# A change to a kernel

A Trainium2 kernel in raw Bass. Each change is traced through the code before it is run; then its result is given, and at the end why.

## The inputs

From the reference program:

~~~python
D_MODEL = 1024
BATCH = 1
SEQ = 1024
DEPTH = 1
GRID_W = 64
CTX_LEN = 256
D_MIX = D_MODEL
D_MLSTM = D_MIX // 2
D_CONV = D_MIX - D_MLSTM
M_HEADS = 4
V_DIM = D_MLSTM // M_HEADS
QK_DIM = V_DIM // 2
D_QK = M_HEADS * QK_DIM
N_GATES = 4 * M_HEADS
CHUNK = 128
CONV_WIDTH = 31
N_EXPERTS = 64
TOP_K = 8
D_EXPERT = D_MODEL // 4
D_SHARED = D_EXPERT
ROUTE_SCALE = 2.5
EXPERT_BLOCK = 128
EPS = 1e-6
IN_SPLITS = (D_QK, 2 * D_QK, 2 * D_QK + D_MLSTM, 2 * D_QK + 2 * D_MLSTM,
             2 * D_QK + 2 * D_MLSTM + N_GATES, 2 * D_QK + 2 * D_MLSTM + N_GATES + D_CONV)
D_IN = 2 * D_QK + 2 * D_MLSTM + N_GATES + 2 * D_CONV
CHUNK_2 = 64
LEFT_CHUNKS = 8
BAND = LEFT_CHUNKS + 1
ATTN_HEADS = 8
HEAD_DIM = 64
D_ATTN = ATTN_HEADS * HEAD_DIM
MAX_REL = 256
REL_FUTURE = CHUNK_2 - 1
N_REL = REL_FUTURE + MAX_REL + 1
D_SSM = D_MODEL // 2
SSM_GROUP = 16
SSM_GROUPS = D_SSM // SSM_GROUP
SSM_STATE = 64
STEP_MIN = 0.001
STEP_MAX = 0.1
N_BRANCH = 2
N_GROUPS = 4
TOP_K_2 = 2
def setup_inputs(seed=0):
    out = dict(first_inputs(seed))
    for name, value in second_inputs(seed + 1).items():
        if name != "x":
            out[name + "_2"] = value
    return out
def setup_inputs(seed=0):
    import zlib
    import numpy as np
    out = dict(_drawn_inputs(seed))
    spreads = {}
    factors = {'conv_ln_b': 2.819,
     'mix_norm_gain_2': 3.657,
     'b_gate_2': 8.0,
     'q_gain_2': 8.0,
     'k_gain_2': 5.985,
     'rel_bias_2': 5.44,
     'ssm_lambda_re_2': 64.0,
     'ssm_log_step_2': 18.887,
     'ssm_b_re_2': 31.728,
     'ssm_b_im_2': 24.624,
     'ssm_c_re_2': 28.848,
     'ssm_c_im_2': 24.952,
     'b_glu_2': 23.275,
     'group_bias_2': 46.705,
     'expert_bias_2': 33.413,
     'ssm_lambda_im_2': 6.289,
     'ffn_norm_gain_2': 4.721}
    for name, (base, spread) in spreads.items():
        noise = np.random.default_rng([zlib.crc32(name.encode()), seed]).standard_normal(out[name].shape)
        drawn = base * np.exp(spread * noise) if base else spread * noise
        out[name] = jnp.asarray(drawn.astype(out[name].dtype))
    for name, factor in factors.items():
        out[name] = (out[name] * factor).astype(out[name].dtype)
    return out
~~~

## The kernel

This version passes the check below. Parts that the changes do not touch are left out, as marked.

~~~python
import math
from contextlib import ExitStack
import concourse.bass as bass
from concourse import mybir
F32 = mybir.dt.float32
F32R = mybir.dt.float32r
I32 = mybir.dt.int32
ACT = mybir.ActivationFunctionType
ALU = mybir.AluOpType
AX_X = mybir.AxisListType.X
P = 128
D = 1024
KD = D // P
T = 1024
NT = T // P
CTX = 256
NC = CTX // P
EPS = 1e-6
# ... lines 19 to 36 left out
    def __init__(self, nc, name):
        self.sem, self.n = nc.alloc_semaphore(name), 0
# ... lines 39 to 43 left out
    def link(self, eng, ins):
        self.then(ins)
        self.wait(eng)
# ... lines 47 to 50 left out
    s.nc, s.A, s.out = nc, A, out
# ... lines 52 to 54 left out
    s.ident = sb("ident", [P, P])
# ... lines 56 to 80 left out
def sem(s, name):
    s.sems.append(s.nc.alloc_semaphore(name))
    return s.sems[-1]
# ... lines 84 to 92 left out
    nc, A = s.nc, s.A
# ... lines 94 to 106 left out
        w_src = A["w_ada"][0].rearrange("(k p) (s n) -> s p k n", p=P, n=D)
# ... lines 108 to 203 left out
    def __init__(self, s, at, slots, products, part, gain_row):
        self.s, self.at, self.slots, self.products, self.part, self.gain_row = s, at, slots, products, part, gain_row
        self.product_ready, self.added = sem(s, "ada_product_ready"), sem(s, "ada_added")
        self.ada_in = [sem(s, f"ada_in{i}") for i in range(2)]
        self.rows_in, self.gain_in = sem(s, "ada_rows_in"), [sem(s, f"ada_gain_in{i}") for i in range(2)]
        self.ada_used, self.finished = sem(s, "ada_used"), sem(s, "ada_finished")
    def load(self, pool):
        A, s = self.s.A, self.s
# ... lines 212 to 245 left out
        to = self.part[:, j % 2, :]
# ... lines 247 to 266 left out
        section, half = 2 + j // 2, j % 2
# ... lines 268 to 288 left out
        summed, inverted, rooted = sem(s, f"{name}_summed"), sem(s, f"{name}_inverted"), sem(s, f"{name}_rooted")
# ... lines 290 to 373 left out
    nc, A = s.nc, s.A
# ... lines 375 to 381 left out
    first = {kind: min(i for i, p in enumerate(plan) if p[0] == kind) for kind in ("qk", "v", "kt", "gt", "o", "ga", "gb")}
# ... lines 383 to 385 left out
        weights, ring, w_ready = s.mixer_weights, s.mixer_weights.ring, s.mixer_weights.ready
# ... lines 387 to 559 left out
    def __init__(self, s):
        self.s = s
        room = s.hcT.rearrange("p k c -> p (k c)")
        self.V = {n: room[:, i * NCOL:(i + 1) * NCOL].rearrange("p (j d h) -> p j d h", j=STEPS, d=2) for i, n in enumerate(self.NAMES)}
        self.ET = room[0:NCOL, 1024:1024 + 3 * P].rearrange("p (c n) -> p c n", c=3)
        self.abs_ready, self.logs_ready, self.lf_ready = (sem(s, f"g_{x}") for x in ("abs_ready", "logs_ready", "lf_ready"))
        self.e_ready, self.e_max, self.scans_ready, self.mt_ready, self.exps_ready = (
            sem(s, f"g_{x}") for x in ("e_ready", "e_max", "scans_ready", "mt_ready", "exps_ready"))
# ... lines 568 to 571 left out
        for to, g0 in ((V["LI"], 0), (V["FG"], H1)):
# ... lines 573 to 585 left out
        c.link(act, act.activation(AB, AB, ACT.Exp, scale=-1.0))
        act.activation(AB, AB, ACT.Ln, bias=1.0).then_inc(self.logs_ready, 1)
# ... lines 588 to 592 left out
    def reduce(self, pool):
        pool.wait_ge(self.e_ready, 1)
        pool.partition_all_reduce(self.flat(self.s.EM), self.flat(self.s.E), P, bass.bass_isa.ReduceOp.max).then_inc(self.e_max, 1)
# ... lines 596 to 614 left out
        of = lambda i: bank[:, i * P:i * P + NCOL].rearrange("p (j d h) -> p j d h", j=STEPS, d=2)
# ... lines 616 to 645 left out
    def __init__(self, s):
        self.ring = s.nc.alloc_sbuf_tensor_at("w_ring", [P, 2, KD, 512], F32, offset=self.AT)
        self.w_in = s.A["w_in"][0].rearrange("(k p) n -> p k n", p=P)
        self.ready = {k: sem(s, f"w_{k}_in") for k in ("qk", "v", "gt", "o", "gab0", "gab1")}
    def load(self, sp, slot, c0, name, to=0, n=512):
        for k in range(0, KD, 4):
            sp.dma_start(self.ring[:, slot, k:k + 4, to:to + n], self.w_in[:, k:k + 4, c0:c0 + n]).then_inc(self.ready[name], 16)
# ... lines 653 to 674 left out
    s.E, s.EM, s.MX, s.EI, s.EN, s.WS, s.EA = (sb(n, [P, STEPS, 2, H1]) for n in ("E", "EM", "MX", "EI", "EN", "WS", "EA"))
# ... lines 676 to 680 left out
def stage_mlstm(s):
# ... lines 682 to 696 left out
    with ExitStack() as stack:
# ... lines 698 to 702 left out
        NM_high, NM_low = (sb(f"NM_{n}", [NCOL, P]) for n in ("high", "low"))
        NM4 = [sb(f"NM4_{n}", [NCOL, H1, P]) for n in ("high", "low")]
        R = lambda ap: ap.bitcast(F32R)
# ... lines 706 to 714 left out
        with nc.Block() as block:
# ... lines 716 to 841 left out
            def _(dve):
# ... lines 843 to 863 left out
                def mask(g):
                    d = pairs[P0 + 2 * g][1]
                    if g == 0:
                        dve.wait_ge(masks_set, 2)
                    dve.wait_ge(maxima_done, g + 1)
                    dve.tensor_tensor(decay[:, g % 2, :, :], s.bank[6].rearrange("p (h n) -> p h n", h=H1),
                                      neg_mask[:, d:d + 1, :].to_broadcast([P, H1, P]), ALU.add).then_inc(masked, 1)
# ... lines 871 to 878 left out
                for p, (j, d, k) in enumerate(pairs):
# ... lines 880 to 884 left out
                    if v >= 0:
# ... lines 886 to 894 left out
                        first = j < (bwd_tile(t) if not d else t + NC)
# ... lines 896 to 923 left out
def stage_mix(s):
# ... lines 925 to 927 left out
    half = lambda u, k: s.bank[4 + 2 * (u % 2) + k // 2][:, (k % 2) * 2 * P:(k % 2 + 1) * 2 * P]
# ... lines 929 to 975 left out
class OutNorm:
    LAG = 2
    def __init__(self, s, name, stack, src_T, src_low, w_src, x_src, gain, shift, rows_to, keep, router, src_high=None, post=None, bias_src=None, y=None):
        self.s, self.src_T, self.src_low, self.w_src, self.x_src = s, src_T, src_low, w_src, x_src
# ... lines 980 to 985 left out
        self.w, self.w_high = sb("w", [P, KD, D]), sb("w_high", [P, KD, D])
# ... lines 987 to 993 left out
        self.ss, self.sums = sb("ss", [P, NT]), sb("sums", [P, NT])
        self.post = None if post is None else s.gpost[:, post, :]
        new = lambda x: sem(s, f"{name}_{x}")
        self.w_in = [new(f"w_in{i}") for i in range(KD // 2)]
        self.b_in, self.x_in, self.w_cut, self.w_ready, self.src_cut = (new(x) for x in ("b_in", "x_in", "w_cut", "w_ready", "src_cut"))
        self.src_ready = [new(f"src_ready_{x}") for x in ("v", "p")]
        self.spread, self.gain_set, self.shift_set = (new(x) for x in ("spread", "gain_set", "shift_set"))
        self.done, self.moved, self.y_summed, self.y_inverted, self.y_rooted, self.y_scaled = (
            new(x) for x in ("done", "moved", "y_summed", "y_inverted", "y_rooted", "y_scaled"))
# ... lines 1003 to 1008 left out
    R = staticmethod(lambda ap: ap.bitcast(F32R))
# ... lines 1010 to 1040 left out
    def store(self, sp, t):
        self.wait_normed(sp, t)
        sp.dma_start(self.rows_to[t * P:(t + 1) * P, :], self.y[:, t % self.SLOTS, :]).then_inc(self.stored[t % self.SLOTS], 16)
    def products(self, pe, i, ks):
        R = self.R
        t, n = divmod(i, 2)
        to = self.s.bank[i % 4]
# ... lines 1048 to 1096 left out
        s, R = self.s, self.R
# ... lines 1098 to 1159 left out
    def take(self, dve, t):
        s = self.s
        for i in (2 * t, 2 * t + 1):
            dve.wait_ge(self.done, i + 1)
# ... lines 1164 to 1170 left out
    def inverse(self, dve, sums, summed, inverted, t):
        one = sums[:, t:t + 1]
        dve.wait_ge(summed, t + 1)
        self.s.dve_c.link(dve, dve.tensor_scalar(one, one, 1.0 / D, EPS, ALU.mult, ALU.add))
        dve.reciprocal(one, one).then_inc(inverted, 1)
    def norm(self, dve, t):
# ... lines 1177 to 1183 left out
        done = dve.scalar_tensor_tensor(self.whole(self.y[:, t % self.SLOTS, :]), self.split(s.x[:, t, :]), self.sums[:, t:t + 1],
                                        self.whole(self.gain_row[:, :]), ALU.mult, ALU.mult)
        if not self.shift:
            done.then_inc(self.normed[0], 1)
            return
        done.then_inc(self.scaled, 1)
        if t % 2 == 0:
            self.add_shift(dve, t)
    def vector(self, dve):
# ... lines 1193 to 1195 left out
        for k in range(0, KD, 2):
            self.src_part(dve, k)
            dve.wait_ge(self.w_cut, k // 2 + 1)
            dve.tensor_tensor(self.R(self.w_low[:, k:k + 2, :]), self.w[:, k:k + 2, :], self.w_high[:, k:k + 2, :], ALU.subtract).then_inc(self.w_ready, 1)
# ... lines 1200 to 1204 left out
        for t in range(NT + self.LAG + 3):
# ... lines 1206 to 1213 left out
            if t < NT and self.post is not None:
                dve.wait_ge(self.y_rooted, t + 1)
                y = self.y[:, t % self.SLOTS, :]
                dve.scalar_tensor_tensor(y, y, self.ss[:, t:t + 1], self.post, ALU.mult, ALU.mult).then_inc(self.y_scaled, 1)
# ... lines 1218 to 1243 left out
class Moe:
    def __init__(self, s, name, E, K, F, acc=None, second=None):
        self.name, self.E, self.K, self.F = name, E, K, F
        self.NB = T * K // P + E
        nc = s.nc
        self.rows = nc.dram_tensor(f"{name}_rows", (T, D), F32, kind="Internal").ap()
        self.acc = nc.dram_tensor(f"{name}_acc", (T, D), F32, kind="Internal").ap() if acc is None else acc
# ... lines 1251 to 1256 stand in the diff
        self.buffers = buffers
        self.raw_at = -(-s.nc.sbuf_base // 32) * 32
        self.raw = []
        self.gu_in = [sem(s, f"{self.name}_gu_in{r}") for r in range(self.RAW)]
        self.dn_in = [sem(s, f"{self.name}_dn_in{r}") for r in range(self.RAW)]
# ... lines 1262 to 1264 left out
    def add_slot(self, s, r):
        self.raw.append(self.buffers.enter_context(s.nc.sbuf_tensor(f"{self.name}_raw{r}", [P, 6144], F32)))
    def load_gate_up(self, sp, e, r):
        for part, src in zip((self.GATE, self.UP), self.sources):
            sp.dma_start(self.raw[r][:, part], src[bass.ds(e, 1), :, :].rearrange("o (p k) f -> p (o k f)", p=P)).then_inc(self.gu_in[r], 16)
    def load_down(self, sp, e, r):
        sp.dma_start(self.raw[r][:, self.DOWN].rearrange("p (k d) -> p k d", d=D),
                     self.sources[2][bass.ds(e, 1), :, :].rearrange("o (k p) d -> p (o k) d", p=P)).then_inc(self.dn_in[r], 16)
# ... lines 1273 to 1278 stand in the diff
        self.s, self.mo, E = s, mo, mo.E
        flat = s.x[:, 0, :]
        self.gate, self.mask = (flat[:, i * NT * E:(i + 1) * NT * E].rearrange("p (t e) -> p t e", e=E) for i in range(2))
        self.w_in, self.logits_done, self.scored = sem(s, "r_w_in"), sem(s, "r_logits_done"), sem(s, "r_scored")
        self.shared = Shared(s, mo)
    def hold(self, stack):
        E = self.mo.E
# ... lines 1286 to 1290 left out
    def load(self, sp):
        A = self.s.A
        sp.dma_start(self.w[:, :, :], A["w_router"][0].rearrange("(p k) e -> p k e", p=P)).then_inc(self.w_in, 16)
        sp.dma_start(self.b[:, :], A["b_router"][0:1, :].to_broadcast([P, self.mo.E])).then_inc(self.w_in, 16)
# ... lines 1295 to 1299 left out
        s, E = self.s, self.mo.E
# ... lines 1301 to 1308 left out
        s, E, H = self.s, self.mo.E, self.HALF
# ... lines 1310 to 1320 left out
        c.then(dve.match_replace(out=self.rest[:, t, :], in_to_replace=self.top[:, t, :], in_values=self.biased[:, t, :], imm_value=NEG))
# ... lines 1322 to 1341 left out
def stage_dispatch(s, mo, gate, mask, start, idx, row_w, side=None):
    nc = s.nc
    E, K, NB, name = mo.E, mo.K, mo.NB, mo.name
    with nc.sbuf_tensor(f"{name}_key", [P, NT, E], F32) as key, nc.sbuf_tensor(f"{name}_blocks", [P, E], F32) as blocks, \
            nc.sbuf_tensor(f"{name}_before", [P, NT + 1, E], F32) as before, nc.sbuf_tensor(f"{name}_ends", [P, E + 1], F32) as ends, \
            nc.sbuf_tensor(f"{name}_base", [P, E], F32) as base, nc.sbuf_tensor(f"{name}_keys", [P, NT, 8], F32) as keys, \
            nc.sbuf_tensor(f"{name}_dest", [P, NT, K], I32) as dest, nc.sbuf_tensor(f"{name}_pair", [P, NT, K, 3], F32) as pair, \
            nc.sbuf_tensor(f"{name}_hit", [P, E], F32) as hit, nc.sbuf_tensor(f"{name}_tok_i", [P, NT], I32) as tok_i, \
            nc.sbuf_tensor(f"{name}_empty_i", [P, P], I32) as empty_i, nc.sbuf_tensor(f"{name}_empty", [P, P, 3], F32) as empty, \
# ... lines 1351 to 1353 left out
        with nc.Block() as block:
# ... lines 1355 to 1377 left out
            def _(pe):
                pe.matmul(s.bank[0][:, 0:NT * E], s.tri_le[:, :], mask[:, :, :].rearrange("p t e -> p (t e)"), start=True, stop=True)
                pe.matmul(s.bank[1][:, 0:NT * E], s.ones[:, :], mask[:, :, :].rearrange("p t e -> p (t e)"), start=True, stop=True).then_inc(ranks_done, 1)
# ... lines 1381 to 1435 left out
def stage_experts(s, mo, start, idx, row_w):
    nc = s.nc
    E, F, NB, name = mo.E, mo.F, mo.NB, mo.name
    KF = F // P
    R = lambda ap: ap.bitcast(F32R)
    with ExitStack() as stack:
# ... lines 1442 to 1444 left out
        raw, RAW = mo.raw, mo.RAW
        low = nc.alloc_sbuf_tensor_at(f"{name}_low", [P, RAW * 6144], F32, offset=mo.raw_at)
        high = nc.alloc_sbuf_tensor_at(f"{name}_high", [P, mo.HIGH * 4096], F32, offset=s.x_at)
# ... lines 1448 to 1457 left out
        hh_ready, hl_ready, down_done, y_ready = (sem(s, f"{name}_{x}") for x in ("hh_ready", "hl_ready", "down_done", "y_ready"))
        w_high, w_low = sem(s, f"{name}_w_high"), sem(s, f"{name}_w_low")
        ig_set, is_set, blank, y_zero, banks_zero = (sem(s, f"{name}_{x}") for x in ("ig_set", "is_set", "blank", "y_zero", "banks_zero"))
        ig_seen, y_seen, w_seen = (sem(s, f"{name}_{x}") for x in ("ig_seen", "y_seen", "w_seen"))
        HEAD = 1
# ... lines 1463 to 1466 left out
        def first_block(eng, e):
            return eng.value_load(start[0:1, bass.ds(e, 1)], min_val=0, max_val=NB)
# ... lines 1469 to 1476 left out
        with nc.Block() as block:
            @block.sync
            def _(sp):
                for e in range(2, RAW):
                    mo.load(sp, e, e)
                with sp.Fori(1, E // 4) as ep:
                    for b in range(4):
                        after = first_block(sp, 4 * ep + b - 3)
                        sp.wait_ge(gu_done, after + HEAD)
# ... lines 1486 to 1491 stand in the diff
                    pool.tensor_copy(ig_now[q][:, :], idx[:, bass.ds(g + 2, 1)]).then_inc(ig_set, 1)
# ... lines 1493 to 1496 left out
                def landed(q, n):
# ... lines 1498 to 1544 left out
            def _(pe):
                slot_before = pe.alloc_register(f"{name}_slot_before")
                for counter in (gu_done, down_done, hid_turned):
                    pe.sem_inc(counter, HEAD)
# ... lines 1549 to 1553 left out
                def down(g, r):
# ... lines 1555 to 1564 left out
                    last.then_inc(down_done, 1)
# ... lines 1566 to 1585 left out
                def expert(e, b, ep, last, lo):
                    lo = first_block(pe, e) if lo is None else lo
                    hi = first_block(pe, e + 1)
                    pe.wait_ge(w_low, 3 * e + 3)
# ... lines 1590 to 1599 left out
            def _(act):
                def cut(e, r, ep):
                    act.wait_ge(mo.gu_in[r], 32 * (ep + 1))
                    for part in (mo.GATE, mo.UP):
                        at = (r % 2) * 4096 + part.start
# ... lines 1605 to 1644 left out
            def _(dve):
                def cut(e, r):
                    for i, part in enumerate((mo.GATE, mo.UP, mo.DOWN)):
                        at = r * 6144 + part.start
                        hi = high_down[:, r * 2048:(r + 1) * 2048] if i == 2 else high[:, (r % 2) * 4096 + part.start:(r % 2) * 4096 + part.stop]
                        dve.wait_ge(w_high, 3 * e + i + 1)
                        dve.tensor_tensor(R(low[:, at:at + 2048]), raw[r][:, part], hi, ALU.subtract).then_inc(w_low, 1)
# ... lines 1652 to 1687 left out
class Shared:
    KF, Y = F1 // P, 4
    AFTER = (2, 4, 5, 6)
    def __init__(self, s, mo):
        self.s, self.mo = s, mo
        self.ws = s.x[:, 1:5, :].rearrange("p a n -> p (a n)").rearrange("p (i k f) -> p i k f", i=2, k=KD)
        self.wsd = s.x[:, 5:5 + self.KF, :]
        self.w_in, self.gu_done, self.silu_ready, self.hid_ready, self.down_done, self.moved = (
            sem(s, f"sh_{x}") for x in ("w_in", "gu_done", "silu_ready", "hid_ready", "down_done", "moved"))
        self.stored = [sem(s, f"sh_stored{i}") for i in range(self.Y)]
# ... lines 1698 to 1700 left out
    def load(self, sp):
        A = self.s.A
        for i, n in enumerate(("ws_gate", "ws_up")):
            src = A[n][0].rearrange("(p k) f -> p k f", p=P)
            sp.dma_start(self.ws[:, i, :, :], src).then_inc(self.w_in, 16)
        sp.dma_start(self.wsd[:, :, :], A["ws_down"][0].rearrange("(k p) d -> p k d", p=P)).then_inc(self.w_in, 16)
    def store(self, sp):
        for t in range(NT):
            sp.wait_ge(self.moved, 2 * (t + 1))
            sp.dma_start(self.mo.acc[t * P:(t + 1) * P, :], self.y[:, t % self.Y, :]).then_inc(self.stored[t % self.Y], 16)
        for slot in range(self.Y):
            sp.wait_ge(self.stored[slot], 16 * NT // self.Y)
    def tensor(self, pe):
# ... lines 1714 to 1724 left out
        for i in range(2 * NT):
# ... lines 1726 to 1733 left out
            last.then_inc(self.down_done, 1)
# ... lines 1735 to 1746 left out
    def vector(self, dve):
        for i in range(2 * NT):
            t, n = divmod(i, 2)
            dve.wait_ge(self.down_done, i + 1)
            if t >= self.Y:
                dve.wait_ge(self.stored[t % self.Y], 16 * (t // self.Y))
            dve.tensor_copy(self.y[:, t % self.Y, n * 512:(n + 1) * 512], self.s.bank[6 + i % 2]).then_inc(self.moved, 1)
# ... lines 1754 to 1759 stand in the diff
    stage_out(s, "out_1", router, src_T=s.hT, src_low=s.hT_cut, w_src=A["w_out"][0], x_src=A["x"][0], gain=gain, shift=shift, rows_to=mo.rows,
# ... lines 1761 to 1772 left out
H2, HD = 8, 64
# ... lines 1774 to 1782 left out
GG = GRP // 2
# ... lines 1784 to 1789 left out
class RelativeBias:
    LO = P - 1 - FUTURE
    def __init__(self, s, stack):
        self.s = s
        self.ext = s.nc.dram_tensor("rel_ext", (H2, REXT + 1), F32, kind="Internal")
        self.at = here(s)
        self.tile = stack.enter_context(s.nc.sbuf_tensor("bias2", [P, H2, KEYS], F32))
        self.row = stack.enter_context(s.nc.sbuf_tensor("rext", [H2, REXT + 1], F32))
        self.rel_in, self.ext_ready, self.stored, self.loaded = (sem(s, f"b_{x}") for x in ("rel_in", "ext_ready", "stored", "loaded"))
    def load(self, sp):
        sp.dma_start(self.row[:, self.LO:self.LO + N_REL], self.s.A["rel_bias_2"][0]).then_inc(self.rel_in, 16)
    def store(self, sp):
        sp.wait_ge(self.ext_ready, 2)
        sp.dma_start(self.ext.ap(), self.row[:, :]).then_inc(self.stored, 16)
# ... lines 1804 to 1809 left out
    def extend(self, dve):
        row, lo, hi = self.row, self.LO, self.LO + N_REL
        dve.wait_ge(self.rel_in, 16)
        self.s.dve_c.link(dve, dve.tensor_scalar(row[:, lo:hi], row[:, lo:hi], -1.0, None, ALU.mult))
        dve.tensor_copy(row[:, 0:lo], row[:, lo:lo + 1].to_broadcast([H2, lo])).then_inc(self.ext_ready, 1)
        dve.tensor_copy(row[:, hi:REXT + 1], row[:, hi - 1:hi].to_broadcast([H2, REXT + 1 - hi])).then_inc(self.ext_ready, 1)
    def mask(self, dve):
        dve.wait_ge(self.loaded, 16 * H2)
        self.s.dve_c.then(dve.memset(self.tile[0:CHUNK2, :, 0:CHUNK2], -NEG))
        self.s.dve_c.then(dve.memset(self.tile[CHUNK2:P, :, KEYS - CHUNK2:KEYS], -NEG))
class SsmParameters:
    LRE, LIM, STEP, MAG, ANG, SH, CH, AR, AI, FR, FI, T0, T1, T2, M8, NR = range(16)
    def __init__(self, s, stack):
# ... lines 1823 to 1890 left out
    def load(self, sp):
        A = self.s.A
# ... lines 1893 to 1912 left out
    def exponent(self, act):
        c = self.s.act_c
        act.wait_ge(self.act_in, 1)
        c.link(act, act.activation(self.p(self.STEP), self.p(self.STEP), ACT.Exp))
        act.sem_inc(self.act_out, 1)
    def sines(self, act):
        c = self.s.act_c
        act.wait_ge(self.act_in, 2)
        c.link(act, act.activation(self.p(self.MAG), self.p(self.T0), ACT.Exp))
        c.link(act, act.activation(self.p(self.SH), self.p(self.T1), ACT.Sin))
        c.link(act, act.activation(self.p(self.CH), self.p(self.T2), ACT.Sin))
        act.sem_inc(self.act_out, 1)
# ... lines 1925 to 1930 left out
    def take_lambda(self, dve):
        c = self.s.dve_c
        dve.wait_ge(self.lam_turned, 1)
        c.link(dve, dve.tensor_copy(self.par[:, 0:3, :], self.s.bank[4][:, 0:3 * GG].rearrange("p (i g) -> p i g", i=3)))
        dve.sem_inc(self.act_in, 1)
        dve.wait_ge(self.c_turned, 1)
        c.link(dve, dve.tensor_copy(self.CT[:, :, :, :].rearrange("p r g c -> p (r g c)"), self.s.bank[5]))
    def angles(self, dve):
# ... lines 1939 to 1951 left out
    def factors(self, dve):
# ... lines 1953 to 1990 left out
    def inputs(self, dve):
        wide = lambda x, n: x.rearrange("p (g o) -> p g o", o=1).to_broadcast([P, GG, n])
        dve.wait_ge(self.b_in, 32)
        self.complex_mul(dve, self.BB[:, 0], self.BB[:, 1], self.B[:, 0], self.B[:, 1], wide(self.p(self.FR), SG), wide(self.p(self.FI), SG), self.scratch[:, 0], self.scratch[:, 1])
        dve.tensor_scalar(self.CN, self.CT[:, 1], -1.0, None, ALU.mult).then_inc(self.inputs_ready, 1)
class BlockEntry:
    Y = 4
    def __init__(self, s, stack, acc, x_src, keep, qk_T, qk_at, v_tok, wide_at, ssm, bias):
        self.s, self.acc, self.x_src, self.keep, self.ssm, self.bias = s, acc, x_src, keep, ssm, bias
# ... lines 2000 to 2003 left out
        at = here(s)
        self.ring = stack.enter_context(nc.sbuf_tensor("w2_ring", [P, 2, KD, 512], F32))
        self.w_low = nc.alloc_sbuf_tensor_at("w2_low", [P, 2, KD, 512], F32, offset=at)
# ... lines 2007 to 2014 stand in the diff
        self.gain_row, self.y_junk, self.x_junk = spare[:, 0:D], spare[:, D:2 * D], s.gpost[:, 0, :]
# ... lines 2016 to 2022 stand in the diff
        self.y_summed, self.y_inverted, self.y_rooted, self.y_scaled = (new(f"y_{x}") for x in ("summed", "inverted", "rooted", "scaled"))
        self.x_summed, self.x_inverted, self.x_rooted, self.x_normed = (new(f"x_{x}") for x in ("summed", "inverted", "rooted", "normed"))
        self.added = [new(f"added_{x}") for x in ("v", "p")]
        self.tile_turned, self.h_ready, self.h_low_ready = new("tile_turned"), new("h_ready"), new("h_low_ready")
        self.w_cut, self.w_ready = new("w_cut"), new("w_ready")
        self.done, self.copied_v, self.copied_a, self.squared, self.reduced = (new(x) for x in ("done", "copied_v", "copied_a", "squared", "reduced"))
        self.inverted, self.rooted, self.restored = new("inverted"), new("rooted"), new("restored")
        self.normed, self.turned, self.moved_v, self.moved_a = (new(x) for x in ("normed", "turned", "moved_v", "moved_a"))
    R = staticmethod(lambda ap: ap.bitcast(F32R))
    def by_act(self, i):
        return i < NT or i % 2 == 1
    def wait_copied(self, eng, i):
        n = sum(self.by_act(j) == self.by_act(i) for j in range(i + 1))
        eng.wait_ge(self.copied_a if self.by_act(i) else self.copied_v, n)
# ... lines 2037 to 2040 left out
    def sync(self, sp):
        s, A = self.s, self.s.A
        w_src = A["w_in_2"][0].rearrange("(k p) n -> p k n", p=P)
# ... lines 2044 to 2046 left out
            sp.dma_start(self.slot(t), self.acc[0][t * P:(t + 1) * P, :]).then_inc(self.acc_in[t % self.Y], 16)
        def load_x(t):
# ... lines 2049 to 2060 stand in the diff
            load_x(t)
# ... lines 2062 to 2072 stand in the diff
        self.bias.spread(sp)
        for t in range(NT):
# ... lines 2075 to 2084 left out
    def product(self, pe, g, t):
        s, R = self.s, self.R
        i, rows = g * NT + t, slice(t * P, (t + 1) * P)
        to = s.bank[i % 4]
        if i >= 4:
            self.wait_copied(pe, i - 4)
        for k in range(KD):
            if t == 0 and k % 4 == 0:
                pe.wait_ge(self.w_ready, 2 * g + k // 4 + 1)
# ... lines 2094 to 2100 stand in the diff
        last.then_inc(self.done, 1)
    def tensor(self, pe):
        s = self.s
        for t in range(NT + 1):
            if t < NT:
                self.turn_tile(pe, t)
            if t >= 1:
# ... lines 2108 to 2114 stand in the diff
            g, m, n = i // 8, (i % 8) // 2, i % 2
            if i % 8 == 0:
# ... lines 2117 to 2119 left out
            for t in range(4):
                last = pe.transpose(s.bank[4 + i % 4][:, t * P:(t + 1) * P], self.toks[g][:, n * 4 + t, m * P:(m + 1) * P], s.ident[:, :])
            last.then_inc(self.turned, 1)
    def gpsimd(self, pool):
        for t in range(NT):
            pool.wait_ge(self.acc_in[t % self.Y], 16 * (t // self.Y + 1))
            pool.dma_start(self.slot(t), self.acc[1][t * P:(t + 1) * P, :], accum_op=ALU.add).then_inc(self.acc_all[t % self.Y], 16)
            if t >= 3 and t % 2 == 1:
# ... lines 2128 to 2135 stand in the diff
            pool.tensor_tensor(self.sq[:, i % 2, :], x, x, ALU.mult).then_inc(self.squared, 1)
        self.ssm.powers(pool)
    def add(self, eng, t):
        eng.wait_ge(self.x_in[t], 16)
        eng.wait_ge(self.y_scaled, t + 1)
        x = self.s.x[:, t, :]
# ... lines 2142 to 2151 stand in the diff
        if g < 2:
            act.wait_ge(self.kept[4 * g + t // 2], 16)
        act.activation(self.toks[g][:, t, :], self.s.bank[i % 4], ACT.Copy).then_inc(self.copied_a, 1)
    def scalar(self, act):
# ... lines 2156 to 2163 stand in the diff
            one = sums[:, which, t:t + 1]
            act.activation(one, one, ACT.Sqrt).then_inc(rooted, 1)
# ... lines 2166 to 2171 left out
        def take(t):
            for h in range(2):
# ... lines 2174 to 2184 stand in the diff
                root(0, t, self.y_inverted, self.y_rooted)
# ... lines 2186 to 2190 left out
            if t == NT:
                self.cut_weights(act, 1)
        for t in range(1, NT, 2):
# ... lines 2194 to 2208 stand in the diff
        for i in range(1, 16, 2):
            g, m, n = i // 8, (i % 8) // 2, i % 2
            act.wait_ge(self.turned, i + 1)
            act.activation(self.qk_T[g][:, m, n * 512:(n + 1) * 512], s.bank[4 + i % 4], ACT.Copy,
                           scale=s.gain_q[:, :] if g == 0 else s.vec2[:, 17:18]).then_inc(self.moved_a, 1)
    def vector(self, dve):
        s, R, sums, ssm = self.s, self.R, self.sums, self.ssm
# ... lines 2216 to 2222 stand in the diff
            dve.wait_ge(self.y_rooted, t + 1)
            dve.scalar_tensor_tensor(self.slot(t), self.slot(t), sums[:, 0, t:t + 1], self.post, ALU.mult, ALU.mult).then_inc(self.y_scaled, 1)
        def norm(t):
            if t == 0:
                dve.wait_ge(self.gain_in, 16)
# ... lines 2228 to 2236 left out
        def low_weights(g):
# ... lines 2238 to 2244 stand in the diff
            g, t = divmod(i, NT)
            if g < 2:
# ... lines 2247 to 2261 stand in the diff
        def restore(t):
# ... lines 2263 to 2273 stand in the diff
                scale(t)
            if 0 <= t - 1 < NT:
                inverse(1, t - 1, self.x_summed, self.x_inverted)
            if t < NT and t % 2 == 0:
# ... lines 2278 to 2310 stand in the diff
            dve.wait_ge(self.turned, i + 1)
# ... lines 2312 to 2318 stand in the diff
        with s.nc.Block() as block:
# ... lines 2320 to 2334 left out
class Attention:
    PAIRS, FIRST = NT * H2 // 2, 3 * P
    def __init__(self, s, stack, qT, kT, v_tok, bias, yT):
        self.s, self.qT, self.kT, self.v_tok, self.bias, self.yT = s, qT, kT, v_tok, bias, yT
        sb = lambda name, shape: stack.enter_context(s.nc.sbuf_tensor(name, shape, F32))
        self.lg, self.pr, self.prT = sb("lg", [P, 2, KEYS]), sb("pr", [P, 2, KEYS]), sb("prT", [P, 2, 2, KEYS])
        self.least, self.sums = sb("least", [P, 2]), sb("sums_a", [P, 2, H2])
        self.rsum = sb("rsum", [P, H2])
        self.inv, self.invT = sb("inv", [P, H2, HD]), sb("invT", [P, H2 // 2, P])
        self.scored, self.biased, self.exped, self.attended = (sem(s, f"t_{x}") for x in ("scored", "biased", "exped", "attended"))
        self.turned_a, self.turned_v, self.moved_a, self.moved_v = (sem(s, f"t_{x}") for x in ("turned_a", "turned_v", "moved_a", "moved_v"))
        self.inverted, self.inv_turned, self.inv_moved, self.divided = (sem(s, f"t_{x}") for x in ("inverted", "inv_turned", "inv_moved", "divided"))
# ... lines 2347 to 2396 left out
    def turn_inverse(self, pe, i):
        s = self.s
        pe.wait_ge(self.inverted, i + 1)
# ... lines 2400 to 2437 left out
    def invert(self, dve, i):
        dve.wait_ge(self.exped, 8 * (i + 1))
        if i >= 1:
            dve.wait_ge(self.inv_turned, i)
        self.s.dve_c.link(dve, dve.reciprocal(self.rsum[:, :], self.sums[:, i % 2, :]))
        dve.tensor_copy(self.inv[:, :, :], self.rsum[:, :].rearrange("p (h o) -> p h o", o=1).to_broadcast([P, H2, HD])).then_inc(self.inverted, 1)
# ... lines 2444 to 2499 left out
def stage_attention(s, qT, kT, v_tok, bias, yT, ssm):
    with ExitStack() as stack:
        at = Attention(s, stack, qT, kT, v_tok, bias, yT)
# ... lines 2503 to 2516 left out
def attention2(s, yT, yT_at, ssm, acc, x_src, keep):
    nc = s.nc
    s.gain_q_set = sem(s, "gain_q_set")
    with ExitStack() as ctx:
# ... lines 2521 to 2524 left out
        bias = RelativeBias(s, ctx)
# ... lines 2526 to 2533 left out
def stage_ssm(s, t, yT):
    nc, A = s.nc, s.A
    q = t["parameters"]
    V, EC, ES, PW, BB = q.V, q.EC, q.ES, q.PW, q.BB
    WT, TM, MG, R, SP, U, UT = (t[n] for n in ("WT", "TM", "MG", "R", "SP", "U", "UT"))
# ... lines 2539 to 2549 left out
    half = lambda b: slice(b * GG // 2, (b + 1) * GG // 2)
# ... lines 2551 to 2777 left out
        t["R"] = sb("ssm_R", [P, 2, GG, NCH])
        stage_ssm(s, t, yT)
def stage_branches(s, yaT, ysT, mT):
    nc, A = s.nc, s.A
# ... lines 2782 to 2784 left out
        w, w_low = (x[:, 0:4, :].rearrange("p a n -> p (a n)").rearrange("p (q k b c) -> p q k b c", q=2, k=KD, b=2)
                    for x in (s.x, s.x_cut))
        w_ready = [sem(s, f"n_w{i}") for i in range(2)]
        done, sigged, merged = sem(s, "n_done"), sem(s, "n_sigged"), sem(s, "n_merged")
        h_cut, h_low_ready, w_cut, w_low_ready = (sem(s, f"n_{x}") for x in ("h_cut", "h_low_ready", "w_cut", "w_low_ready"))
        w_src = A["w_in_2"][0].rearrange("(k p) n -> p k n", p=P)
        wb_src = A["w_branch_2"][0].rearrange("(k p) n -> p k n", p=P)
        R = lambda ap: ap.bitcast(F32R)
# ... lines 2793 to 2872 left out
    def __init__(self, s, mo, gate, mask):
        self.s, self.mo, self.gate, self.mask = s, mo, gate, mask
        self.w_in, self.logits_done, self.to_exp, self.exped = (sem(s, f"q_{x}") for x in ("w_in", "logits_done", "to_exp", "exped"))
# ... lines 2876 to 2882 left out
    def load(self, sp):
        A, w, b, NL, w_in = self.s.A, self.w, self.b, self.NL, self.w_in
        sp.dma_start(w[:, :, 0:NG2], A["w_group_router_2"][0].rearrange("(p k) e -> p k e", p=P)).then_inc(w_in, 16)
        sp.dma_start(w[:, :, NG2:NL], A["w_expert_router_2"][0].rearrange("(p k) e -> p k e", p=P)).then_inc(w_in, 16)
        sp.dma_start(b[:, 0:NG2], A["group_bias_2"].to_broadcast([P, NG2])).then_inc(w_in, 16)
        sp.dma_start(b[:, NG2:NL], A["expert_bias_2"].to_broadcast([P, E2])).then_inc(w_in, 16)
# ... lines 2889 to 2908 left out
        s, NL, gate, mask = self.s, self.NL, self.gate, self.mask
# ... lines 2910 to 2953 left out
    nc, A = s.nc, s.A
    mo = Moe(s, "moe2", E2, TOP2, F2, acc=s.out[0])
    v = VEC["ffn_norm_gain_2"]
    gain = lambda k: s.vec[:, v + k:v + k + 1]
    gate, mask = (s.gpost[:, 0, i * NT * E2:(i + 1) * NT * E2].rearrange("p (t e) -> p t e", t=NT) for i in range(2))
# ... lines 2959 to 2970 left out
    nc, A = s.nc, s.A
# ... lines 2972 to 3012 left out
~~~

## The check

Each version is built for the chip and then run in the instruction-level simulator with its race detector on. The run must end, and the outputs must be finite and agree with the reference within bounds. A version can fail by a data race, a semaphore race, a deadlock, NaN or inf, wrong values, a read of memory that it has not written, or a refusal by the build. The simulator fills memory that was never written with NaN and refuses most reads of bytes that still belong to an earlier tile.

## Change 1, to the kernel above

~~~diff
--- before.py
+++ after.py
@@ -1251,6 +1251,7 @@
         self.accs = [self.acc] if second is None else [self.acc, second]
         self.spare = nc.dram_tensor(f"{name}_spare", (P, D), F32, kind="Internal").ap()
         self.table = nc.dram_tensor(f"{name}_table", (self.NB * P, 3), F32, kind="Internal").ap()
+        self.follow = None
     RAW, HIGH = 4, 2
     GATE, UP, DOWN = slice(0, 2048), slice(2048, 4096), slice(4096, 6144)
     def hold_weights(self, s, buffers, w_gate, w_up, w_down):
@@ -1273,6 +1274,18 @@
     def load(self, sp, e, r):
         self.load_gate_up(sp, e, r)
         self.load_down(sp, e, r)
+class FirstWeights:
+    def __init__(self, s):
+        self.s, self.landed = s, [sem(s, f"w2_first_in{h}") for h in range(2)]
+    def load(self, sp, at):
+        s = self.s
+        self.raw = s.nc.alloc_sbuf_tensor_at("w2_first", [P, KD, 512], F32, offset=at)
+        self.low = s.nc.alloc_sbuf_tensor_at("w2_first_low", [P, KD, 512], F32, offset=at)
+        w_src = s.A["w_in_2"][0].rearrange("(k p) n -> p k n", p=P)
+        for h in range(2):
+            sp.dma_start(self.raw[:, 4 * h:4 * h + 4, :], w_src[:, 4 * h:4 * h + 4, 0:512]).then_inc(self.landed[h], 16)
+        for h in range(2):
+            sp.wait_ge(self.landed[h], 16)
 class Router1:
     HALF = NT // 2
     def __init__(self, s, mo):
@@ -1486,6 +1499,10 @@
                         mo.load_gate_up(sp, 4 * ep + b, b)
                         sp.wait_ge(down_done, after + 1 + HEAD)
                         mo.load_down(sp, 4 * ep + b, b)
+                if mo.follow:
+                    after = first_block(sp, E - RAW + 1)
+                    sp.wait_ge(down_done, after + 1 + HEAD)
+                    mo.follow(sp, mo.raw_at)
             @block.gpsimd
             def _(pool):
                 def gather(g, q):
@@ -1754,6 +1771,8 @@
 def ffn1(s):
     nc, A = s.nc, s.A
     mo = Moe(s, "moe1", E1, TOP1, F1, second=s.second_sum)
+    s.first_weights = FirstWeights(s)
+    mo.follow = s.first_weights.load
     gain, shift = (lambda k: s.mod[:, 3, k, 0:1]), (lambda k: s.mod[:, 2, k, 0:1])
     x_kept = nc.dram_tensor("x1_kept", (T, D), F32, kind="Internal").ap()
     router = Router1(s, mo)
@@ -2007,8 +2026,10 @@
         self.ss = stack.enter_context(nc.sbuf_tensor("qk_ss", [P, 2, NT * H2], F32))
         whole = bias.tile[:, :, :].rearrange("p h n -> p (h n)")
         self.h_high = nc.alloc_sbuf_tensor_at("h2_high", [P, KD, T], F32, offset=qk_at)
-        first = nc.alloc_sbuf_tensor_at("w2_high_qv", [P, KD, 512], F32, offset=wide_at)
-        self.w_high = (first, nc.alloc_sbuf_tensor_at("w2_high_k", [P, KD, 512], F32, offset=bias.at), first)
+        high = lambda x, to: nc.alloc_sbuf_tensor_at(f"w2_high_{x}", [P, KD, 512], F32, offset=to)
+        self.w_high = (high("q", at), high("k", bias.at), high("v", wide_at))
+        self.w_raw = (s.first_weights.raw[:, :, :], self.ring[:, 1], self.ring[:, 0])
+        self.w_cut_low = (s.first_weights.low[:, :, :], self.w_low[:, 1], self.w_low[:, 0])
         self.sq = whole[:, KD * 512:KD * 512 + 1024].rearrange("p (a n) -> p a n", a=2)
         self.y = v_tok[:, :, :].rearrange("p t n -> p (t n)").rearrange("p (a n) -> p a n", a=self.Y)
         spare = ssm.ES.rearrange("p g n -> p (g n)")
@@ -2016,7 +2037,7 @@
         self.post = s.gpost[:, 1, :]
         self.sums = stack.enter_context(nc.sbuf_tensor("entry_sums", [P, 2, NT], F32))
         new = lambda x: sem(s, f"a_{x}")
-        self.gain_in, self.ring_in = new("gain_in"), [[new(f"ring_in{g}{h}") for h in range(2)] for g in range(3)]
+        self.gain_in, self.ring_in = new("gain_in"), [None] + [[new(f"ring_in{g}{h}") for h in range(2)] for g in (1, 2)]
         self.acc_all = [new(f"acc_all{i}") for i in range(self.Y)]
         self.acc_in, self.x_in = [new(f"acc_in{i}") for i in range(self.Y)], [new(f"x_in{t}") for t in range(NT)]
         self.kept = [new(f"kept{t}") for t in range(NT)]
@@ -2049,12 +2070,11 @@
             sp.dma_start(s.x[:, t, :], self.x_src[t * P:(t + 1) * P, :]).then_inc(self.x_in[t], 16)
         def load_weights(g):
             for h in range(2):
-                sp.dma_start(self.ring[:, g % 2, 4 * h:4 * h + 4, :], w_src[:, 4 * h:4 * h + 4, g * 512:(g + 1) * 512]).then_inc(self.ring_in[g][h], 16)
+                sp.dma_start(self.w_raw[g][:, 4 * h:4 * h + 4, :], w_src[:, 4 * h:4 * h + 4, g * 512:(g + 1) * 512]).then_inc(self.ring_in[g][h], 16)
         load_acc(0)
         load_x(0)
         load_acc(1)
         sp.dma_start(self.gain_row, A["mix_norm_gain_2"][0:1, :].to_broadcast([P, D])).then_inc(self.gain_in, 16)
-        load_weights(0)
         load_x(1)
         for t in range(2, NT):
             load_acc(t)
@@ -2062,11 +2082,11 @@
             if t == 5:
                 load_weights(1)
         self.bias.load(sp)
+        self.bias.store(sp)
         sp.wait_ge(self.y_scaled, NT)
         sp.wait_ge(self.x_summed, NT)
+        sp.wait_ge(self.done, NT)
         self.ssm.load(sp)
-        self.bias.store(sp)
-        sp.wait_ge(self.done, NT)
         load_weights(2)
         sp.wait_ge(self.done, 2 * NT)
         sp.wait_ge(self.reduced, 2 * NT)
@@ -2094,7 +2114,7 @@
             if g == 0 and k % 4 == 0:
                 pe.wait_ge(self.h_low_ready, 2 * t + k // 4 + 1)
             x_high, x_low = R(self.h_high[:, k, rows]), R(s.hT_cut[:, k, rows])
-            w_high, w_low = R(self.w_high[g][:, k, :]), R(self.w_low[:, g % 2, k, :])
+            w_high, w_low = R(self.w_high[g][:, k, :]), R(self.w_cut_low[g][:, k, :])
             pe.matmul(to, x_high, w_high, start=(k == 0), stop=False)
             pe.matmul(to, x_high, w_low, start=False, stop=False)
             last = pe.matmul(to, x_low, w_high, start=False, stop=(k == KD - 1))
@@ -2108,7 +2128,7 @@
                 self.product(pe, 0, t - 1)
         for g in (1, 2):
             for t in range(NT):
-                if (g, t) == (1, 4):
+                if (g, t) == (1, 2):
                     self.ssm.tensor(pe)
                 self.product(pe, g, t)
         for i in range(16):
@@ -2128,8 +2148,8 @@
                 self.add(pool, t - 2)
         self.add(pool, NT - 1)
         for i in range(2 * NT):
-            g, t = divmod(i, NT)
-            self.wait_copied(pool, i)
+            t, g = divmod(i, 2)
+            self.wait_copied(pool, g * NT + t)
             if i >= 2:
                 pool.wait_ge(self.reduced, i - 1)
             x = self.toks[g][:, t, :]
@@ -2142,10 +2162,11 @@
         eng.tensor_tensor(x, x, self.slot(t), ALU.add).then_inc(self.added[t % 2], 1)
     def cut_weights(self, act, g):
         for h in range(2):
-            act.wait_ge(self.ring_in[g][h], 16)
+            if g:
+                act.wait_ge(self.ring_in[g][h], 16)
             if g == 2:
                 act.wait_ge(self.done, NT)
-            act.activation(self.R(self.w_high[g][:, 4 * h:4 * h + 4, :]), self.ring[:, g % 2, 4 * h:4 * h + 4, :], ACT.Copy).then_inc(self.w_cut, 1)
+            act.activation(self.R(self.w_high[g][:, 4 * h:4 * h + 4, :]), self.w_raw[g][:, 4 * h:4 * h + 4, :], ACT.Copy).then_inc(self.w_cut, 1)
     def copy_act(self, act, i):
         act.wait_ge(self.done, i + 1)
         g, t = divmod(i, NT)
@@ -2156,8 +2177,7 @@
         s, R, sums = self.s, self.R, self.sums
         def sum_y(t):
             act.wait_ge(self.acc_all[t % self.Y], 16 * (t // self.Y + 1))
-            if t >= 1:
-                act.wait_ge(self.y_summed, t)
+            act.wait_ge(self.y_summed, t + 1)
             act.activation(self.y_junk, self.slot(t), ACT.Square, accum_out=sums[:, 0, t:t + 1]).then_inc(self.y_summed, 1)
         def root(which, t, inverted, rooted):
             act.wait_ge(inverted, t + 1)
@@ -2174,11 +2194,11 @@
                 act.wait_ge(self.tile_turned, 2 * t + h + 1)
                 act.activation(R(self.h_high[:, 4 * h:4 * h + 4, t * P:(t + 1) * P]),
                                s.bank[4 + 2 * (t % 2) + h].rearrange("p (k q) -> p k q", k=4), ACT.Copy).then_inc(self.h_ready, 1)
+        act.activation(self.y_junk[:, 0:1], s.ident[:, 0:1], ACT.Sqrt).then_inc(self.y_summed, 1)
+        self.cut_weights(act, 0)
         for t in range(NT + 4):
             if t < NT:
                 sum_y(t)
-            if t == 1:
-                self.cut_weights(act, 0)
             if 0 <= t - 2 < NT:
                 take(t - 2)
             if t < NT:
@@ -2194,15 +2214,13 @@
             self.copy_act(act, NT + t)
             if t == 3:
                 self.cut_weights(act, 2)
-        self.ssm.exponent(act)
+                self.ssm.exponent(act)
+            if t == 5:
+                self.ssm.sines(act)
         act.wait_ge(self.inverted, 1)
-        act.activation(self.ss[:, 0, :], self.ss[:, 0, :], ACT.Sqrt).then_inc(self.rooted, 1)
+        act.activation(self.ss[:, :, :], self.ss[:, :, :], ACT.Sqrt).then_inc(self.rooted, 1)
         for t in range(1, NT, 2):
             self.copy_act(act, 2 * NT + t)
-            if t == 3:
-                self.ssm.sines(act)
-        act.wait_ge(self.inverted, 2)
-        act.activation(self.ss[:, 1, :], self.ss[:, 1, :], ACT.Sqrt).then_inc(self.rooted, 1)
         act.activation(s.gain_q[:, :], s.vec2[:, 16:17], ACT.Copy, scale=-HD ** -0.5).then_inc(s.gain_q_set, 1)
         act.wait_ge(s.gain_q_set, 1)
         act.wait_ge(self.restored, NT)
@@ -2216,7 +2234,7 @@
         c = s.dve_c
         def inverse(which, t, summed, inverted):
             one = sums[:, which, t:t + 1]
-            dve.wait_ge(summed, t + 1)
+            dve.wait_ge(summed, t + 2 - which)
             c.link(dve, dve.tensor_scalar(one, one, 1.0 / D, EPS, ALU.mult, ALU.add))
             dve.reciprocal(one, one).then_inc(inverted, 1)
         def scale(t):
@@ -2238,7 +2256,7 @@
             for h in range(2):
                 dve.wait_ge(self.w_cut, 2 * g + h + 1)
                 half = slice(4 * h, 4 * h + 4)
-                dve.tensor_tensor(R(self.w_low[:, g % 2, half, :]), self.ring[:, g % 2, half, :], self.w_high[g][:, half, :],
+                dve.tensor_tensor(R(self.w_cut_low[g][:, half, :]), self.w_raw[g][:, half, :], self.w_high[g][:, half, :],
                                   ALU.subtract).then_inc(self.w_ready, 1)
         def copy(i):
             dve.wait_ge(self.done, i + 1)
@@ -2247,15 +2265,15 @@
                 dve.wait_ge(self.kept[4 * g + t // 2], 16)
             dve.tensor_copy(self.toks[g][:, t, :], s.bank[i % 4]).then_inc(self.copied_v, 1)
         def reduce(i):
-            g, t = divmod(i, NT)
+            t, g = divmod(i, 2)
             dve.wait_ge(self.squared, i + 1)
             dve.tensor_reduce(self.ss[:, g, t * H2:(t + 1) * H2], self.sq[:, i % 2, :].rearrange("p (a e) -> p a e", e=HD), AX_X, ALU.add).then_inc(self.reduced, 1)
-        def invert(g):
-            dve.wait_ge(self.reduced, NT * (g + 1))
-            c.link(dve, dve.tensor_scalar(self.ss[:, g, :], self.ss[:, g, :], 1.0 / HD, EPS, ALU.mult, ALU.add))
-            dve.reciprocal(self.ss[:, g, :], self.ss[:, g, :]).then_inc(self.inverted, 1)
+        def invert():
+            dve.wait_ge(self.reduced, 2 * NT)
+            c.link(dve, dve.tensor_scalar(self.ss[:, :, :], self.ss[:, :, :], 1.0 / HD, EPS, ALU.mult, ALU.add))
+            dve.reciprocal(self.ss[:, :, :], self.ss[:, :, :]).then_inc(self.inverted, 1)
         def norm_heads(g):
-            dve.wait_ge(self.rooted, g + 1)
+            dve.wait_ge(self.rooted, 1)
             flat = self.toks[g].rearrange("p a b -> p (a b)").rearrange("p (a e) -> p a e", e=HD)
             r = self.ss[:, g, :].rearrange("p (a o) -> p a o", o=1).to_broadcast([P, NT * H2, HD])
             dve.tensor_tensor(flat, flat, r, ALU.mult).then_inc(self.normed, 1)
@@ -2263,11 +2281,10 @@
             dve.wait_ge(self.done, 2 * NT + t + 1)
             rows = slice(t * P, (t + 1) * P)
             dve.tensor_tensor(s.hT[:, :, rows], s.hT_cut[:, :, rows], self.h_high[:, :, rows], ALU.add).then_inc(self.restored, 1)
+        low_weights(0)
         for t in range(NT + 2):
             if t < NT:
                 inverse(0, t, self.y_summed, self.y_inverted)
-            if t == 1:
-                low_weights(0)
             if 0 <= t - 2 < NT:
                 take(t - 2)
             if t < NT:
@@ -2278,33 +2295,32 @@
                 self.add(dve, t)
             if 0 <= t - 1 < NT:
                 norm(t - 1)
+        self.bias.extend(dve)
         low_weights(1)
-        self.bias.extend(dve)
         ssm.spread_steps(dve)
         for t in range(NT):
             if t % 2 == 0:
                 copy(NT + t)
-            reduce(t)
+            reduce(2 * t)
+            reduce(2 * t + 1)
+            if t == 3:
+                ssm.take_lambda(dve)
+                low_weights(2)
             if t == 4:
-                low_weights(2)
+                ssm.angles(dve)
             if t == 6:
-                ssm.take_lambda(dve)
-        invert(0)
-        norm_heads(0)
+                ssm.factors(dve)
+        invert()
+        ssm.inputs(dve)
         for t in range(NT):
             if t % 2 == 0:
                 copy(2 * NT + t)
-            reduce(NT + t)
             if t >= 1:
                 restore(t - 1)
-            if t == 1:
-                ssm.angles(dve)
-            if t == 4:
-                ssm.factors(dve)
+            if t in (0, 1):
+                norm_heads(t)
             if t == 5:
-                ssm.inputs(dve)
-        invert(1)
-        norm_heads(1)
+                self.bias.mask(dve)
         restore(NT - 1)
         for i in range(0, 16, 2):
             g, m, n = i // 8, (i % 8) // 2, i % 2
@@ -2312,7 +2328,6 @@
             dve.wait_ge(self.restored, NT)
             dve.tensor_scalar(self.qk_T[g][:, m, n * 512:(n + 1) * 512], s.bank[4 + i % 4], s.vec2[:, 16 + g:17 + g],
                               -HD ** -0.5 if g == 0 else 1.0, ALU.mult, ALU.mult).then_inc(self.moved_v, 1)
-        self.bias.mask(dve)
 def stage_qkv(s, acc, x_src, keep, qk_T, qk_at, v_tok, wide_at, bias, ssm):
     with ExitStack() as stack:
         entry = BlockEntry(s, stack, acc, x_src, keep, qk_T, qk_at, v_tok, wide_at, ssm, bias)
~~~

### Trace

1. Hunks in order.
   - `Moe` gains `follow`.
   - `FirstWeights` adds two semaphores and two overlaid tensors of 8*512*4 = 16384 bytes per partition.
   - The sync queue of `stage_experts` calls `mo.follow` after its `Fori`, and `ffn1` sets it.
   - `BlockEntry` gives `w_high` three places (`at`, `bias.at`, `wide_at`) and takes the group 0 raw and low weights from `FirstWeights`.
   - `ring_in[0]` goes, with its load.
   - The sync queue stores the bias row earlier and delays `ssm.load` to `done` 8.
   - PE reads `w_cut_low` and runs `ssm.tensor` at (1,2).
   - Pool squares alternate q and k.
   - ACT gets a one-column Sqrt that increments `y_summed`, an early `cut_weights(0)`, an earlier `exponent` and `sines`, and one Sqrt over `ss`.
   - DVE follows with new counts, one `invert`, and `norm_heads` and `bias.mask` moved inside the last loop.

2. Does the expert tail overwrite live weights? Raw slot 0 spans 6144 floats from `raw_at`, and the new tensor takes the first 4096, the gate and up parts. With E=64 and RAW=4, slot 0 last holds expert 60. `first_block(sp, E - RAW + 1)` reads `start[61]`, its end. The wait `down_done >= after + 1 + HEAD` is the one the loop uses before `load_down`. PE waits `w_low` at `3 * e + 3` before expert 60's products, and DVE had waited `w_high`, so the raw reads, the in-place low writes and the PE reads all precede that count. Experts 61 to 63 use slots 1 to 3, from byte 24576 up. Closed.

3. Can that wait hang? The count asked for belongs to blocks up to expert 60, and PE goes on through expert 63. Nothing on PE needs the follow load. The tail then waits 16 on each `landed`, so the bytes are in SBUF before the sync queue leaves its block.

4. Who writes `w2_first` before its first read? The two DMAs write k 0-3 and k 4-7 under that name. `cut_weights(0)` skips `ring_in` because the load ended in the earlier Block. ACT writes `w_high[0]`, increments `w_cut` to 1 and 2, and `low_weights(0)` waits 1 and 2, then writes `w2_first_low` in place. PE waits `w_ready` 1 and 2. High and low are written through `R`, so the F32R operands are produced as before.

5. Does another writer reach these 16 KiB in between? The allocations of `attention2` are left out, so the overlap cannot be formed. The printed order puts `ssm.load` and `load_weights(2)` behind `done` 8, after the last group 0 product. Writes before that include x, acc slots, spare, `h_high`, `hT_cut`, both ring slots, `sums`, `s.gpost[:, 0, :]`, bias row and bias tile. No printed line places one of these at `raw_at`. This stays a residual risk.

6. Ring places: the q high weights fill ring bytes 0-16383, slot 0. k raw goes to slot 1. v raw goes to slot 0 after `done` 8, when PE has finished q, and DVE's read of q high precedes `w_ready` and hence PE. The k high weights at `bias.at` are dead at `done` 16, which the sync queue awaits before `bias.spread`. `sq` starts at float 4096, beyond k high. Closed.

7. `y_summed`: the one-column Sqrt gives 1. `sum_y(0)` waits 1 and makes 2; `inverse(0,0)` waits 0+2-0 = 2. At t=7 ACT waits 8 and makes 9; DVE waits 9. For `which` = 1 the wait is t+1, unchanged. All increments are on ACT. The input column of `ident` is 0 or 1, so its Sqrt is finite. The junk write is ordered before `sum_y(0)` by the wait.

8. Sync early part: `bias.store` waits `ext_ready` 2. DVE reaches `extend` after the entry loop, whose loads were all issued before, `load_weights(1)` at t=5 included. `done` 8 needs only group 0. No cycle.

9. The second loop, by hand.
   - DVE t=0: `copy(8)`, then reduces 0 and 1. Pool i=0 waits ACT copy 0, and i=1 waits index 8, DVE's first copy.
   - t=1: pool i=3 needs index 9, ACT's copy at its t=1.
   - t=2: `copy(10)` needs `done` 11, behind `ssm.tensor` on PE; its data comes after `done` 8, already past.
   - t=3: reduce 7 needs index 11, which ACT copies before `cut_weights(2)`. `take_lambda` gives `act_in` 1 and `low_weights(2)` waits `w_cut` 6, which ACT reaches before `exponent`.
   - t=4: `copy(12)`, reduces 8 and 9, then `angles` after `exponent`.
   - t=5: reduce 11 needs index 13, copied by ACT before `sines`.
   - t=6: `factors` meets finished `sines`.
   - t=7: reduce 15 needs index 15 from ACT.
   - No loop of waits forms.

10. `sq` slots: pool at i waits `reduced >= i - 1`, so the reader of slot i%2 at i-2 is done. Index mapping agrees: pool and `reduce` both use `divmod(i, 2)` as (t, g). `ss` columns t*8..t*8+7 of row g are each written once, and `invert` waits 16.

11. Roots: `inverted` 1 precedes one Sqrt over both rows, `rooted` 1 precedes `norm_heads(0)` and `(1)`. `normed` still reaches 1, then 2. Squares on pool are finished by `reduced` 16, so normalising `toks[1]` at t=1 races with nothing.

12. `bias.mask` at t=5 waits for the eight loads. The sync queue issues them after `done` 16 and `reduced` 16, both met before DVE enters the last loop. Does `restore` or `copy(20)` hold them? No. Other readers of the tile, `sq` and k high, are finished by those waits.

13. Does earlier SSM work hit banks or live weights? `ssm.tensor` writes banks 4 and 5; products 8 and 9 use banks 0 and 1. `product(0,6)` waits `h_low_ready` for tile 6, the last user of banks 4 and 5. The scratch placement of `angles`, `factors` and `powers` is in left-out lines. `powers` needs pool's square 15, formerly reachable while v products ran, so v high at `wide_at` was exposed to it before too.

14. Weighed: every count traced agrees and no cycle forms. The riskiest access is the unguarded ACT read of `w2_first` across stages. Its landing is closed by `sp.wait_ge(self.landed[h], 16)`, while its survival rests on unseen placement, with `ssm.load` behind `done` 8 in support. The forecast is a pass, with a small share for an overlap race.

Verdict before the run: it passes the check (chance of passing: 77 in 100).

### Result

The version passed the check.

## Why change 1 passed

A near version failed with a semaphore race:

~~~text
SemaphoreRace: Pool (I-8223) clears semaphore 103:w2_first_in0 from 16 to 0 but is not ordered after these increments of it, which may then land after it:
  SP (I-5754) (incremented it to 16)
~~~

From that version to this one:

~~~diff
--- before.py
+++ after.py
@@ -1285,4 +1285,6 @@
         for h in range(2):
             sp.dma_start(self.raw[:, 4 * h:4 * h + 4, :], w_src[:, 4 * h:4 * h + 4, 0:512]).then_inc(self.landed[h], 16)
+        for h in range(2):
+            sp.wait_ge(self.landed[h], 16)
 class Router1:
     HALF = NT // 2
@@ -2036,5 +2038,5 @@
         self.sums = stack.enter_context(nc.sbuf_tensor("entry_sums", [P, 2, NT], F32))
         new = lambda x: sem(s, f"a_{x}")
-        self.gain_in, self.ring_in = new("gain_in"), [s.first_weights.landed] + [[new(f"ring_in{g}{h}") for h in range(2)] for g in (1, 2)]
+        self.gain_in, self.ring_in = new("gain_in"), [None] + [[new(f"ring_in{g}{h}") for h in range(2)] for g in (1, 2)]
         self.acc_all = [new(f"acc_all{i}") for i in range(self.Y)]
         self.acc_in, self.x_in = [new(f"acc_in{i}") for i in range(self.Y)], [new(f"x_in{t}") for t in range(NT)]
@@ -2161,5 +2163,6 @@
     def cut_weights(self, act, g):
         for h in range(2):
-            act.wait_ge(self.ring_in[g][h], 16)
+            if g:
+                act.wait_ge(self.ring_in[g][h], 16)
             if g == 2:
                 act.wait_ge(self.done, NT)
~~~

The place most easily broken is the handover of the group 0 weights. The expert stage starts two DMAs in `FirstWeights.load`, and `cut_weights(0)` reads them in a later Block. This version ends the load with `sp.wait_ge(self.landed[h], 16)` for both halves, so SP has seen each full count before it leaves the stage. The reader then needs no semaphore, hence `if g:` and `[None]` in `ring_in`.

The near version had no such wait. It kept `s.first_weights.landed` in `ring_in` and let ACT wait for 16 later. Its message names the result: Pool clears `w2_first_in0` from 16 to 0 with nothing ordering the clear after SP's increment (I-5754). The line that issues the clear is left out; likely it belongs to the cleanup between stages. An ACT wait placed after such a clear could have found 0 (not run).

The deciding rule comes from the message: a clear must be ordered after every earlier increment of that semaphore. The DMA page supports the wait for 16, since only the full count means that all data landed.

The slot is free by `down_done, after + 1 + HEAD`, and the group 0 products finish before `ssm.load` by `self.done, NT`. Whether anything else overlays the bytes rests on left-out placement.

On a chip. No chip run of this version is shown, and a pass in the simulator leaves that open.

The trace in hindsight. The forecast was right. Steps 3 and 14 cite the deciding line, but only for the landing of the data; the semaphore clear, which the near version failed on, is nowhere considered.

Step 3's "belongs to blocks up to expert 60" rests on left-out lines: the head increment plus `after` blocks gives `after + 1`, while the wait asks `after + 2`, so one more increment is needed, whose source is not printed. The run shows that the wait is met.

Steps 5 and 13 rest on left-out placements, and step 6 on an unprinted `here`. The pass settles their overlap doubts for the simulator's run, as well as the counts in steps 7, 9 and 10.

To carry over. When a DMA is started in one stage for a reader in a later one, check both that its bytes survive and that its semaphore's increments are waited for before any cleanup can clear that semaphore.
